# A change to a kernel

A Trainium2 kernel in raw Bass. Each change is traced through the code before it is run; then its result is given, and at the end why.

## The inputs

From the reference program:

~~~python
D_MODEL = 2048
BATCH = 1
SEQ = 512
DEPTH = 1
MEM_LEN = 256
A_HEADS = 6
A_HEAD_DIM = 128
A_KV_RANK = 256
IDX_HEADS = 16
IDX_DIM = 64
TOPK_MAX = 256
Q_BLOCK = 128
B_HEADS = 12
B_KV_HEADS = 2
B_HEAD_DIM = 64
WINDOW = 128
BAND_BLOCK = 128
C_HEADS = 4
C_HEAD_DIM = 128
NUM_BUCKETS = 32
MAX_DISTANCE = 128
EPS = 1e-6
A_WIDTH = A_HEADS * A_HEAD_DIM
B_WIDTH = B_HEADS * B_HEAD_DIM
B_KV_WIDTH = B_KV_HEADS * B_HEAD_DIM
C_WIDTH = C_HEADS * C_HEAD_DIM
N_BRANCH = 3
IN_SIZES = (A_WIDTH, A_KV_RANK, IDX_HEADS * IDX_DIM, IDX_DIM, IDX_HEADS, A_WIDTH,
            B_WIDTH, B_KV_WIDTH, B_KV_WIDTH, B_WIDTH,
            C_WIDTH, C_WIDTH,
            N_BRANCH * D_MODEL)
IN_COLS = sum(IN_SIZES)
HEAD_DIM = 64
MIX_WIDTH = D_MODEL
N_HEADS_A = (MIX_WIDTH // 2) // HEAD_DIM
N_HEADS_B = (MIX_WIDTH // 2) // HEAD_DIM
WIDTH_A = N_HEADS_A * HEAD_DIM
WIDTH_B = N_HEADS_B * HEAD_DIM
IN_WIDTH = 4 * WIDTH_A + 4 * WIDTH_B
T5_MAX_DISTANCE = 1024
GRID_W = 64
NA_ROWS = 8
def setup_inputs(seed=0):
    out = dict(first_inputs(seed))
    for name, value in second_inputs(seed + 1).items():
        if name != "x":
            out[name + "_2"] = value
    return out
def setup_inputs(seed=0):
    import zlib
    import numpy as np
    out = dict(_drawn_inputs(seed))
    spreads = {}
    factors = {'norm_g': 4.299,
     'kv_norm_g': 8.0,
     'idx_k_ln_g': 7.492,
     'idx_k_ln_b': 8.0,
     'q_norm_a': 8.0,
     'k_norm_a': 8.0,
     'q_norm_b': 8.0,
     'k_norm_b': 8.0,
     'sinks_b': 27.52,
     'mem_norm_g': 8.0,
     'q_norm_c': 8.0,
     'k_norm_c': 8.0,
     'gate_bias': 8.0,
     't5_bias_2': 7.757,
     'na_rpb_2': 6.154,
     'ln_bias_2': 2.842}
    for name, (base, spread) in spreads.items():
        noise = np.random.default_rng([zlib.crc32(name.encode()), seed]).standard_normal(out[name].shape)
        drawn = base * np.exp(spread * noise) if base else spread * noise
        out[name] = __import__('jax').numpy.asarray(drawn.astype(out[name].dtype))
    for name, factor in factors.items():
        out[name] = (out[name] * factor).astype(out[name].dtype)
    return out
~~~

## The kernel

This version passes the check below. Parts that the changes do not touch are left out, as marked.

~~~python
from contextlib import ExitStack
import numpy as np
import concourse.bass as bass
from concourse import mybir
F32 = mybir.dt.float32
F32R = mybir.dt.float32r
ACT = mybir.ActivationFunctionType
ALU = mybir.AluOpType
AX = mybir.AxisListType
P = 128
D, T, MEM = 2048, 512, 256
KT = D // P
TB = T // P
GC = 256
CK = 8
# ... lines 16 to 27 left out
G_IQ, G_Q, G_GATE, G_MIX = 8, 12, 20, 28
G_UP, G_WO, G_IN2, G_OUT2 = 52, 60, 68, 100
N_GROUPS = 108
G_S0, G_S1 = G_Q + 2, G_MIX
C_S0 = 2 * G_S0
# ... lines 33 to 73 left out
def constants():
# ... lines 75 to 85 left out
    for half in range(2):
        pick[[32 * half, 64 + 32 * half], half] = 1.0
# ... lines 88 to 97 left out
def build_kernel(nc, wst, xt_in, mem_in, par_in, con_in, pos_in, tab1_in, tab2_in, rpb_in, lng_in, lnb_in, out):
    out_v = out.rearrange("a (b p) d -> (a b) p d", p=P)
    x_d = nc.dram_tensor("x_d", [KT, P, T], F32).ap()
# ... lines 101 to 118 left out
    with ctx:
# ... lines 120 to 124 left out
        def sb_at(name, shape, at, dt=F32):
            return nc.alloc_sbuf_tensor_at(name, shape, dt, offset=at)
        def sem(name):
            return ctx.enter_context(nc.semaphore(name))
        KB = 1024
        W_AT, RA, RB, Y = region(48 * KB), region(64 * KB), region(64 * KB), region(0)
        w_raw = [sb_at(f"w_raw{i}", [P, CK * GC], W_AT + 8 * KB * i) for i in range(2)]
        w_hi = [sb_at(f"w_hi{i}", [P, CK * GC], W_AT + 8 * KB * (2 + i), F32R) for i in range(2)]
        w_lo = [sb_at(f"w_lo{i}", [P, CK * GC], W_AT + 8 * KB * (4 + i), F32R) for i in range(2)]
        act_a = [sb_at(f"act_a{i}", [P, KT, T], RA + 32 * KB * i, F32R) for i in range(2)]
        act_b = [sb_at(f"act_b{i}", [P, KT, T], RB + 32 * KB * i, F32R) for i in range(2)]
        o_raw = sb_at("o_raw", [P, KT, T], RB + 32 * KB)
        x_raw = sb_at("x_raw", [P, KT, T], RB + 32 * KB)
        mem_t = [sb_at(f"mem_t{i}", [P, KT, MEM], RB + 16 * KB * i, F32R) for i in range(2)]
        mem_raw = sb_at("mem_raw", [P, 8, 2 * MEM], Y)
        pos = sb_at("pos", [97, ROW_A + ROW_B + ROW_2], RB)
        rows_1a = sb_at("rows_1a", [HEADS_A, ROW_A], RB + 24 * KB)
        rows_1b = sb_at("rows_1b", [ITEMS_B, 2 * ROW_B], RB + 27 * KB)
# ... lines 143 to 146 left out
        raw_m = w_raw + [sb_at(f"raw_m{i}", [P, CK * GC], RA + 8 * KB * i) for i in range(2)]
        hi_m = w_hi + [sb_at(f"hi_m{i}", [P, CK * GC], RA + 16 * KB + 8 * KB * i, F32R) for i in range(2)]
        lo_m = w_lo + [sb_at(f"lo_m{i}", [P, CK * GC], RA + 48 * KB + 8 * KB * i, F32R) for i in range(2)]
        ik_hi_w = sb_at("ik_hi_w", [P, CK * GC], RB + 8 * KB, F32R)
        ik_lo_w = sb_at("ik_lo_w", [P, CK * GC], RB + 16 * KB, F32R)
        o = 32 * KB
        ckv_t = [sb_at(f"ckv_t{i}", [P, 2, T], RB + o + 4 * KB * i, F32R) for i in range(2)]
        ckv_n = sb_at("ckv_n", [P, TB, 256], RB + o + 8 * KB)
        ckv_f = sb_at("ckv_f", [P, 2, T], RB + o + 12 * KB)
        bkv_n = sb_at("bkv_n", [P, TB, 256], RB + o + 16 * KB)
        kb_n = sb_at("kb_n", [P, TB, 2, 2, 64], RB + o + 20 * KB)
        ik_n = sb_at("ik_n", [P, TB, 80], RB + o + 24 * KB)
        ik_f = sb_at("ik_f", [80, T], RB + o + 26 * KB)
        ik_d = sb_at("ik_d", [P, TB, 2, 64], RB + o + 26 * KB)
        kt_b = sb_at("kt_b", [P, 2, T], RB + o + 12 * KB)
        kt_a = sb_at("kt_a", [P, HEADS_A, T], RB + o)
        mem_kn = sb_at("mem_kn", [P, 2, C_W], Y + 8 * KB)
        mem_vn = sb_at("mem_vn", [P, 2, C_W], Y + 12 * KB)
        k_nat = sb_at("k_nat", [P, TB, A_W], RB)
        v_nat = sb_at("v_nat", [P, TB, A_W], RB + 12 * KB)
        kt_c = sb_at("kt_c", [P, HEADS_C, MEM], RB + o + 20 * KB)
        sq_w = sb_at("sq_w", [P, 1024], RB + o + 28 * KB)
        score = sb_at("score", [P, TB, T], RB)
        qb1 = [sb_at(f"qb1{i}", [P, T], RB + 8 * KB + 2 * KB * i) for i in range(2)]
        kb1 = [sb_at(f"kb1{i}", [P, T], RB + 12 * KB + 2 * KB * i) for i in range(2)]
        vb1 = [sb_at(f"vb1{i}", [P, TB, P], RB + 16 * KB + 2 * KB * i) for i in range(2)]
        gb1 = [sb_at(f"gb1{i}", [P, T], RB + 20 * KB + 2 * KB * i) for i in range(2)]
        iq_hi = [sb_at(f"iq_hi{i}", [P, T], RB + o + 2 * KB * i, F32R) for i in range(2)]
        iq_lo = [sb_at(f"iq_lo{i}", [P, T], RB + o + 2 * KB * (2 + i), F32R) for i in range(2)]
        ik_parts = [sb_at(f"ik_part{i}", [P, T], RB + o + 2 * KB * (4 + i), F32R) for i in range(2)]
        bb1 = [sb_at(f"bb1{i}", [P, 2 * ROW_B - P], RB + 24 * KB + 3 * KB * i) for i in range(2)]
        qkvg = [[sb_at(f"qkvg{i}{c}", [P, T], RA + 2 * KB * (4 * i + c), F32R if c < 2 else F32) for c in range(4)]
                for i in range(2)]
        qk_lo_a = [[sb_at(f"qk_lo_a{i}{c}", [P, T], Y + 2 * KB * (2 * i + c), F32R) for c in range(2)] for i in range(2)]
        qk_lo_n = [[sb_at(f"qk_lo_n{i}{c}", [P, T], RA + (16, 60)[i] * KB + 2 * KB * c, F32R) for c in range(2)] for i in range(2)]
        q_raw = [sb_at(f"q_raw{i}", [P, T], RA + (24, 22)[i] * KB) for i in range(2)]
        b2 = [sb_at(f"b2_{i}", [P, 896], RA + (16, 56)[i // 2] * KB + 3584 * (i % 2)) for i in range(4)]
        nl = [sb_at(f"nl{i}", [P, 8, 64], RA + 24 * KB + 2 * KB * i) for i in range(2)]
        nb = [sb_at(f"nb{i}", [P, 4, 8, 32], (RA + 28 * KB if i < 2 else Y) + 4 * KB * (i % 2)) for i in range(4)]
        v_tok_a = [sb_at(f"v_tok_a{i}", [P, 4, P], RA + 36 * KB + 2 * KB * i) for i in range(2)]
        v_tok_n = [sb_at(f"v_tok_n{i}", [P, 4, 2, P], RA + (40, 36)[i] * KB) for i in range(2)]
        flip = sb_at("flip", [P, 4, 256], Y + 16 * KB)
        flip_a = [flip, sb_at("flip_a1", [P, 4, 256], RA + 40 * KB)]
        flip_n = [flip, sb_at("flip_n1", [P, 4, 256], RA + 56 * KB)]
        prob2_t = [sb_at(f"prob2_t{i}", [P, 4, 256], RA + 48 * KB + 4 * KB * i) for i in range(2)]
        th_2 = sb_at("th_2", [P, 2, T], RA + 44 * KB)
        z = sb_at("z", [P, TB, D], RA)
        ln_g = sb_at("ln_g", [P, D], RA + 32 * KB)
        ln_b = sb_at("ln_b", [P, D], RA + 40 * KB)
        w_hi_x = [sb_at("w_hi_x0", [P, CK * GC], RA + 48 * KB, F32R), sb_at("w_hi_x1", [P, CK * GC], Y, F32R)]
        w_lo_x = [sb_at("w_lo_x0", [P, CK * GC], RA + 56 * KB, F32R), sb_at("w_lo_x1", [P, CK * GC], Y + 8 * KB, F32R)]
        last_hi_w = [w_hi[0], w_hi_x[0], w_hi_x[1], w_hi[1]]
        last_lo_w = [w_lo[0], w_lo_x[0], w_lo_x[1], w_lo[1]]
        stage = [sb_at(f"stage{i}", [P, 2, T], Y + 4 * KB * i) for i in range(2)]
        prob = sb_at("prob", [P, 4, T], Y + 8 * KB)
        prob1_t = sb_at("prob1_t", [P, 4, 256], Y + 16 * KB)
        prob1_tk = [sb_at(f"prob1_tk{i}", [P, 4, P], RB + (30, 62)[i] * KB) for i in range(2)]
        flip_1 = [sb_at(f"flip_1{i}", [P, 4, 256], RB + 52 * KB + 4 * KB * i) for i in range(2)]
        o_st = [sb_at(f"o_st{i}", [P, T], Y + 20 * KB + 2 * KB * i) for i in range(2)]
        rbc = sb_at("rbc", [P, T], Y + 16 * KB)
        rdiag = sb_at("rdiag", [P, TB, P], Y + 18 * KB)
        tr_h = [sb_at(f"tr_h{i}", [P, T], Y + 2 * KB * i) for i in range(4)]
        sq_q = sb_at("sq_q", [P, 2, T], Y + 8 * KB)
        ssq_rows = sb_at("ssq_rows", [P, 256], W_AT + 44 * KB)
# ... lines 211 to 220 stand in the diff
        m_acc = sb_at("m_acc", [P, 2, T], Y + 12 * KB)
        m_tmp = sb_at("m_tmp", [P, 2, T], Y + 16 * KB)
        xr = [sb_at(f"xr{i}", [P, 2, T], Y + 8 * KB + 4 * KB * i) for i in range(2)]
        x1_flip = [sb_at(f"x1_flip{i}", [P, 2, T], Y + 16 * KB + 4 * KB * i) for i in range(2)]
        xw = [sb_at(f"xw{i}", [P, 4, T], Y + 8 * KB + 8 * KB * i) for i in range(2)]
        s0 = Y + 24 * KB
        params = sb_at("params_sb", [P, N_PAR], s0)
        con = sb_at("con", [P, N_CON], s0 + 512)
        s1 = s0 + 512 + 4 * N_CON + 64
        s1 = -(-s1 // 64) * 64
        small_at = [s1]
        def small(name, shape):
            n = 4
            for d in shape[1:]:
                n *= d
            t = sb_at(name, shape, small_at[0])
            small_at[0] += -(-n // 32) * 32
            return t
        tab1 = small("tab1", [97, 18])
        tab2 = small("tab2", [97, 16])
        ssq = small("ssq", [P, 8])
        rstd = small("rstd", [P, 8])
        ssk = small("ssk", [P, 24])
        rsk = small("rsk", [P, 24])
        stats = small("stats", [P, TB, 6])
        st_z = small("st_z", [P, TB, 24])
        mv = small("mv", [P, TB, 2])
        half_b = small("half_b", [P, 48])
        kqg = small("kqg", [P, 3])
        iw = small("iw", [P, TB * 16])
        ik_t = small("ik_t", [P, T])
        ssq_q = small("ssq_q", [P, 128])
        rq = small("rq", [P, 128])
        mx = small("mx", [P, 4, 2])
        nmx = small("nmx", [P, 4, 2])
        rs = small("rs", [P, 4, 2])
        es = small("es", [P, 4, 2])
        neg_sink = small("neg_sink", [P, HEADS_B])
# ... lines 259 to 290 left out
        IQ0 = KT + 1
        pb_s, pe_s, brow_out = sem("bias_psum_and_w_part_used"), sem("bias_copied_and_first_quarter_copied"), sem("brow_out")
# ... lines 293 to 295 left out
        sp_t, sp_c, sp_o = sem("special_transposed"), sem("special_normed"), sem("special_out")
        kv_psum, kv_act, kv_dve = sem("kv_psum"), sem("kv_act"), sem("kv_dve")
        kst_k, kst_v = sem("k_stored"), sem("v_stored")
# ... lines 299 to 301 left out
        pt_used, q1_s, qv_s, q3_read, gc_s = pb_s, pe_s, rows_s, rd_s, rb_s
        X0, SQ0, PB0, ROWS0, RD0 = 16, 12, 6, 2, 1
# ... lines 304 to 327 left out
        x_stored, xq_loaded = ol_s[0:4], ol_s[4:6]
# ... lines 329 to 366 left out
        def rows_t(pe, s, kts, act, banks, first_k=0, last_k=KT - 1):
            for kt in kts:
                for n in range(2):
                    k = CK * s + kt
# ... lines 371 to 373 left out
        def rows_kt(pe, s, kt, act, blocks, width, banks, w):
            k = CK * s + kt
            for b in range(blocks):
                last = mm3(pe, bank[banks[b]][:, 0:width], act[0][:, k, b * P:(b + 1) * P],
                           act[1][:, k, b * P:(b + 1) * P], wt(w_hi[s], kt, 0, width, w),
                           wt(w_lo[s], kt, 0, width, w), start=(k == 0), stop=(k == KT - 1))
            return last
        def group_rows(pe, g, act, blocks, width, banks, w=GC, between=None):
            for s in range(2):
                chunk_ready(pe, 2 * g + s)
                for kt in range(CK):
# ... lines 385 to 402 left out
        def evac_act(step, half):
            return 2 * step + (52 + half)
        def evac_dve(step, half):
            return 2 * step + (28 + half)
# ... lines 407 to 428 left out
        WINDOW_PIECES = [(cb, w, max(32 * w - s, 0), min(32 * w + 32 - s, 32), max(s, 32 * w) % 32)
                         for cb, s in enumerate(BLK_START) for w in range(2) if s < 32 * w + 32 and s + 32 > 32 * w]
# ... lines 431 to 521 left out
        def _(pe):
# ... lines 523 to 527 left out
            def wide_kt(c, kt, act, blocks, banks):
                k = 4 * (c % 4) + kt
                for b in range(blocks):
                    last = mm3(pe, bank[banks[b]][:], act[0][:, k, b * P:(b + 1) * P], act[1][:, k, b * P:(b + 1) * P],
                               wt((hi_m[c % 4] if c < 8 else w_hi[c % 2]), kt, 0, 512, 512),
                               wt((lo_m[c % 4] if c < 8 else w_lo[c % 2]), kt, 0, 512, 512),
                               start=(k == 0), stop=(k == KT - 1))
# ... lines 535 to 604 left out
            def ik_half(c, hi, lo):
                chunk_ready(pe, c)
                for kt in range(CK):
                    k = CK * (c - C_IK) + kt
                    last = mm3(pe, bank[2][0:80, :], wt(hi, kt, 0, 80, 80), wt(lo, kt, 0, 80, 80),
                               act_a[0][:, k, :], act_a[1][:, k, :], start=(k == 0), stop=(k == KT - 1))
# ... lines 611 to 622 left out
            for kind in range(2):
                chunk_ready(pe, C_KVUP + kind)
                for b in range(TB):
# ... lines 626 to 631 left out
                    for half in range(2):
                        for kt in range(2):
                            last = mm3(pe, bank[KV_BANK[u % 2] + half][:, 0:384], ckv_t[0][:, kt, b * P:(b + 1) * P],
                                       ckv_t[1][:, kt, b * P:(b + 1) * P], wt(w_hi[kind], kt, half * 384, 384, A_W),
                                       wt(w_lo[kind], kt, half * 384, 384, A_W), start=(kt == 0), stop=(kt == 1))
# ... lines 637 to 652 left out
            def turn_keys(blocks):
                pe.wait_ge(sp_c, 3)
                for b in blocks:
                    pe.wait_ge(sp_o, 3 + max(b - 1, 0))
# ... lines 657 to 660 left out
            def proj(g, banks, between=None):
                wait_read(g - 2)
                for c in range(2):
                    chunk_ready(pe, 2 * g + c)
                    rows_t(pe, c, range(CK), act_a, banks).then_inc(chunk_used, 1)
                    if c == 0 and between:
                        between()
            def x_part(c, i, h, j):
                k = CK * c + j
                if i in (0, 1, 6):
                    return act_a[h][:, k + (4 if i else 0), 256 * (i == 6):256 * (i == 6) + 256]
                return t_x[c][(3, 0, 1, 2)[i - 2]][h][:, j, :]
            def quarter_group(g, between=None):
                wait_read(g - 2)
                for c in range(2):
                    n = 2 * g + c - C_S0
                    for i in range(7):
# ... lines 678 to 688 left out
                        for j in range(4):
                            for m, (l, r) in enumerate(((0, 0), (1, 0), (0, 1))):
# ... lines 691 to 693 left out
                        last.then_inc(pt_used if i < 6 else chunk_used, 1)
                    if c == 0 and between:
                        between()
            def turn_mem_keys():
                pe.wait_ge(sp_c, 4)
                pe.wait_ge(sp_o, 6)
# ... lines 700 to 704 left out
            def ssq(i, s):
# ... lines 706 to 708 left out
                for half in range(2):
                    for n in range(2):
                        r = 64 * n + 32 * half
                        last = pe.matmul(bank[4][r:r + 32, 0:256], con[:, at:at + 32], sq_q[:, n, 256 * half:256 * half + 256],
# ... lines 713 to 728 left out
            pe.wait_ge(sp_o, 8)
# ... lines 730 to 735 left out
            for g in range(G_GATE + 2, G_S1):
# ... lines 737 to 753 left out
            def idx_units(t, par):
                pe.wait_ge(i_rel, 6 * t + 6)
                for j in range(3):
                    tb = 3 - j
                    for n, (q, k) in enumerate(((iq_hi, 0), (iq_lo, 0), (iq_hi, 1))):
                        for e in range(2):
                            half = slice(64 * e, 64 * e + 64)
                            ins = pe.matmul(bank[2 + 3 * e + j][:, 0:P * (tb + 1)], q[par][half, tb * P:(tb + 1) * P],
                                            ik_parts[k][half, 0:P * (tb + 1)], start=(n == 0), stop=(n == 2))
# ... lines 763 to 781 left out
            def qk(kind, it, k, q, kk):
                tb = tb_of(k)
                if kind == "B":
                    c0 = BAND0(k)
                    for e in range(2):
                        half = slice(64 * e, 64 * e + 64)
                        pe.matmul(logit1(kind, k, e)[:, 256 * (k % 2) + c0:256 * (k % 2) + 256], q[half, tb * P:(tb + 1) * P],
                                  kk[half, (tb - 1) * P + c0:(tb + 1) * P], start=True, stop=True)\
# ... lines 790 to 843 left out
            def up_group(j, first=False):
                for s in range(2):
                    chunk_ready(pe, 2 * j + (2 * G_UP + s))
                    for kt in range(CK):
                        k = CK * s + kt
# ... lines 849 to 859 left out
                        if k == CK - 1:
# ... lines 861 to 863 left out
            def parts_split(pe, k, parts, before):
                for n, (k0, k1) in enumerate(parts):
# ... lines 866 to 890 left out
            def qk2(kind, step, cc, par):
# ... lines 892 to 894 left out
                def keys(t, half):
                    if kind == "A2":
                        return t[half, :]
                    return t[half, :].rearrange("p (r c) -> p r c", c=64)[:, :, BLK_START[cc]:BLK_START[cc] + 32]
                for n, (q, k) in enumerate(((q_h, k_h), (q_l, k_h), (q_h, k_l))):
                    for e in range(2):
                        half = slice(64 * e, 64 * e + 64)
                        ins = pe.matmul(logit_bank(kind, step, cc, e)[:, off:off + w], q[half, c * P:(c + 1) * P], keys(k, half),
# ... lines 903 to 976 left out
            def y_split(pe, k):
                for n, (k0, k1) in enumerate(PARTS_2):
# ... lines 979 to 981 left out
            def out_products(n_out, s, c, kts, blocks):
                for kt in kts:
                    k = CK // 2 * c + kt
                    if n_out == 0:
                        y_split(pe, k)
                    for b in blocks:
                        for n, (l, r) in enumerate(((0, w_hi), (1, w_hi), (0, w_lo))):
                            last = pe.matmul(bank[4 * s + b][:], act_b[l][:, k, b * P:(b + 1) * P],
                                             wt(r[c % 2], kt, 0, 2 * GC, 2 * GC),
                                             start=(k == 0 and n == 0), stop=(k == KT - 1 and n == 2),
# ... lines 992 to 1014 left out
            def out_group(n_out, s):
# ... lines 1016 to 1019 left out
                for c in range(4):
# ... lines 1021 to 1026 left out
                    out_products(n_out, s, c, range(CK // 2), range(2 if early else 0, TB)).then_inc(chunk_used, 1)
# ... lines 1028 to 1030 left out
            for b in range(TB):
# ... lines 1032 to 1037 left out
                for c in range(4):
                    if b == 0:
                        chunk_ready(pe, 2 * G_OUT2 + 12 + c)
                    for kt in range(CK // 2):
                        k = CK // 2 * c + kt
                        for n, (l, r) in enumerate(((0, last_hi_w), (1, last_hi_w), (0, last_lo_w))):
                            last = pe.matmul(dst[:], act_b[l][:, k, b * P:(b + 1) * P], wt(r[c], kt, 0, 2 * GC, 2 * GC),
                                             start=False, stop=(k == KT - 1 and n == 2),
# ... lines 1046 to 1048 left out
        def _(act):
# ... lines 1050 to 1087 left out
            def tr_hi(i):
                act.wait_ge(th_s, i + 1)
                if i == KT // 2:
# ... lines 1091 to 1173 left out
            for b in range(4):
                act.wait_ge(x_stored[b], 64)
# ... lines 1176 to 1189 left out
                act.activation(sq_q[:, 1, :], bank[4 * s + 1][:], ACT.Square).then_inc(ev_act, 1)
            def x_sum_hi(c, n):
                act.wait_ge(xs_t, X0 + 4 * c + n + 1)
                copy(t_x[c][n][0][:], x_raw_t[c][n][:]).then_inc(xs_hi, 1)
            def part_w_hi(c, parts):
                n = c - C_S0
                for i in parts:
                    if i < 3:
                        act.wait_ge(w_loaded[c % 2], 8 * (c - c % 2) - 16)
                    else:
                        act.wait_ge(ws_s, X0 + 4 * n + i - 2)
                    if n == 0:
                        act.wait_ge(chunk_used, c - 1 if i < 4 else c)
                    elif i < 6:
                        act.wait_ge(pt_used, PB0 + 6 * (n - 1) + i + 1)
                    else:
                        act.wait_ge(chunk_used, c)
                    copy(pt_w[i][0][:], w_part(c, i)).then_inc(pt_hi if i < 6 else hi_ready, 1)
            def quarters_first(g):
                summed(g)
                i, s = (g - G_Q) // 2, g % 2
                if g < G_GATE:
                    act.wait_ge(staged_out[s], 16 * i + 48)
                else:
                    act.wait_ge(qssq, 9)
                    act.wait_ge(ev_dve, g - 1)
                copy((stage[s] if g < G_GATE else gate_c)[:, 0, 256:512], quarter(g, 0)).then_inc(q1_s, 1)
            def quarters_out(g):
                if g < G_GATE:
                    act.wait_ge(qssq, g - G_Q + 1)
                    act.wait_ge(ev_dve, g)
                    act.activation(sq_q[:], stage[g % 2][:], ACT.Square).then_inc(ev_act, 1)
                else:
                    act.wait_ge(gc_s, RD0 + g - G_GATE + 1)
                    act.activation(th_g[:], gate_c[:], ACT.Tanh, scale=0.5).then_inc(ev_act, 1)
            split_hi(act, 2 * G_Q + 1, 1)
            for n in range(4):
                x_sum_hi(0, n)
            split_hi(act, 2 * G_Q + 2, 0)
# ... lines 1229 to 1234 stand in the diff
            def mix_out(g, i, par, t0):
                summed(g)
                act.wait_ge(staged_out[par], 8 * (g - par) - 48)
                for n in range(2):
                    act.activation(stage[par][:, n, :], bank[n][:], ACT.Tanh, scale=0.5,
                                   bias=half_b[:, bass.ds(4 * i + (2 * t0 + 2 * par + n), 1)])\
                        .then_inc((mix_h, ev_act)[n], 1)
            def idx_query_hi(i, par):
                act.wait_ge(iq_loaded[par], 16 * i + 16)
                copy(iq_hi[par][:], qb1[par][:]).then_inc(tt_s, 1)
            for g in range(G_S0, G_S1):
                part_w_hi(2 * g + 1, range(7))
                if g + 1 < G_S1:
                    part_w_hi(2 * g + 2, range(6))
                else:
                    act.wait_ge(pt_used, PB0 + 6 * (2 * G_S1 - 1 - C_S0) + 2)
                    split_hi(act, 2 * G_S1, 0)
                    act.wait_ge(pt_used, PB0 + 6 * (2 * G_S1 - 1 - C_S0) + 5)
                    copy(ik_parts[0][:], ik_t[:]).then_inc(tt_s, 1)
                    idx_query_hi(0, 0)
                quarters_first(g)
                if g + 1 < G_S1:
                    part_w_hi(2 * g + 2, range(6, 7))
                quarters_out(g)
                if g == G_GATE + 1:
                    act.wait_ge(rq_s, 1)
                    act.activation(ssq_q[:], rq[:], ACT.Sqrt).then_inc(rt_s, 1)
            act.wait_ge(ev_dve, G_S1 - 1)
            def idx_act(i, last=False):
                for par in range(2):
                    g, t = 2 * i + (G_MIX + par), 2 * i + par
                    for e in range(2):
                        for j in range(3):
                            ui = 6 * t + (6 + 3 * e + j)
                            w = P * (4 - j)
                            act.wait_ge(i_psum, 6 * t + (7 + 2 * j + e))
                            act.wait_ge(i_acc, ui - 2)
                            act.activation(prob[:, j, 0:w], bank[2 + 3 * e + j][:, 0:w], ACT.Relu).then_inc(i_rel, 1)
                        split_hi(act, 2 * g + (1 + e), 1 - e)
                    if not (last and par):
                        idx_query_hi(i + par, 1 - par)
                    mix_out(g, i, par, 0)
            with act.Fori(0, 3) as i:
                idx_act(i)
            idx_act(3, last=True)
            def exp(kind, it, k, sink=None):
                u = 4 * it + k
                act.wait_ge(m_ready, u + 1)
                if kind == "B":
                    for e in range(2):
                        c0 = 256 * e + BAND0(k)
                        act.activation(prob[:, k, c0:256 * e + 256], prob[:, k, c0:256 * e + 256], ACT.Exp,
                                       bias=nmx[:, k, e:e + 1], accum_out=rs[:, k, e:e + 1])
                    for e in range(2):
                        last = act.activation(es[:, k, e:e + 1], sink[:, e:e + 1], ACT.Exp, bias=nmx[:, k, e:e + 1])
                    last.then_inc(e_ready, 1)
                else:
                    w = width_of(kind, k)
                    act.activation(prob[:, k, 0:w], prob[:, k, 0:w], ACT.Exp, bias=nmx[:, k, 0:1],
# ... lines 1294 to 1424 left out
        def _(dve):
# ... lines 1426 to 1451 left out
            def tr_scale(i):
                dve.wait_ge(rbc_s, 1)
                if i >= 4:
                    dve.wait_ge(tt_s, i - 3)
                    dve.wait_ge(tl_s, i - 3)
                    dve.wait_ge(x_stored[i % 4], 16 * (i // 4))
# ... lines 1458 to 1495 left out
            for i in range(KT):
                if i + 1 < KT:
                    tr_scale(i + 1)
                if i == KT // 2:
# ... lines 1500 to 1512 left out
            for n, (k, q, dim) in enumerate((("k_b", 0, 64), ("k_c", 6, 128), ("k_a", 10, 128))):
# ... lines 1514 to 1571 left out
            def keys_out(blocks):
                for b in blocks:
# ... lines 1574 to 1577 left out
                    scaled(kt_a[:, 4:6, cols], bank[bk + 1][:, 0:256].rearrange("p (h t) -> p h t", t=P), kqg[:, 2:3])\
                        .then_inc(sp_o, 1)
# ... lines 1580 to 1615 left out
            for b in range(4):
                dve.wait_ge(x_stored[b], 64)
# ... lines 1618 to 1622 left out
                    last = scaled(c, c, rsk[:, 6 * b + h:6 * b + h + 1])
            last.then_inc(sp_c, 1)
            dve.wait_ge(sp_t, 3)
            dve.tensor_scalar(ik_t[:], bank[6][:], pcol("ik_g"), pcol("ik_b"), ALU.mult, ALU.add).then_inc(sp_o, 2)
            split_lo(dve, 2 * G_IQ + 4, 0)
            dve.wait_ge(sp_t, 4)
            for kv in range(2):
                last = scaled(kt_b[:, kv, :], bank[4 + kv][:], kqg[:, 0:1])
            last.then_inc(sp_o, 1)
            dve.wait_ge(ev_act, 5)
            sum_sq(mem_kn[:].rearrange("p b (h d) -> p (b h) d", d=P), 8, P)
            means(8, P)
            split_lo(dve, 2 * G_IQ + 5, 1)
            iq_out(G_IQ + 1, 1)
            inverse(5, 8)
            for b in range(2):
                for h in range(HEADS_C):
                    c = mem_kn[:, b, h * P:(h + 1) * P]
                    last = scaled(c, c, rsk[:, 4 * b + h:4 * b + h + 1])
            last.then_inc(sp_c, 1)
            split_lo(dve, 2 * G_IQ + 6, 0)
            keys_out((0, 1))
            split_lo(dve, 2 * G_IQ + 7, 1)
            iq_out(G_IQ + 2, 0)
            split_lo(dve, 2 * G_IQ + 8, 0)
            keys_out((2, 3))
            iq_out(G_IQ + 3, 1)
            def mem_keys_out():
                dve.wait_ge(sp_t, 9)
                for n in range(2):
                    last = scaled(kt_c[:, 2 * n:2 * n + 2, :], bank[4 + n][:].rearrange("p (h t) -> p h t", t=MEM), kqg[:, 1:2])
                last.then_inc(sp_o, 1)
            def q_out(s):
                summed(G_Q + s)
                dve.wait_ge(staged_out[s], 48)
                dve.wait_ge(qsq, s + 1)
                dve.tensor_copy(stage[s][:, 0, :], bank[3 * s][:])
                dve.wait_ge(ev_act, G_Q + s)
                dve.tensor_copy(stage[s][:, 1, :], bank[4 * s + 1][:]).then_inc(ev_dve, 1)
# ... lines 1662 to 1672 stand in the diff
            def x_sum_lo(c, n):
                dve.wait_ge(xs_t, X0 + 4 * c + n + 1)
                dve.wait_ge(xs_hi, SQ0 + 4 * c + n + 1)
                dve.tensor_tensor(t_x[c][n][1][:], x_raw_t[c][n][:], t_x[c][n][0][:].bitcast(F32), ALU.subtract).then_inc(xs_lo, 1)
            def part_w_lo(c, parts):
                for i in parts:
                    if i < 6:
                        dve.wait_ge(pt_hi, SQ0 + 6 * (c - C_S0) + i + 1)
                    else:
                        dve.wait_ge(hi_ready, c + 1)
                    dve.tensor_tensor(pt_w[i][1][:], w_part(c, i), pt_w[i][0][:].bitcast(F32), ALU.subtract)\
                        .then_inc(pt_lo if i < 6 else lo_ready, 1)
            def quarters(g):
                n = g - G_S0
                dst = (stage[g % 2] if g < G_GATE else gate_c)
                p1, left, right = dst[:, 0, 256:512], slice(0, 256), slice(256, 512)
                dve.wait_ge(q1_s, PB0 + n + 1)
                dve.tensor_tensor(dst[:, 0, left], quarter(g, 1), p1, ALU.add)
                dve.tensor_tensor(dst[:, 1, left], quarter(g, 5), p1, ALU.add).then_inc(qv_s, 1)
                dve.wait_ge(qv_s, ROWS0 + 4 * n + 1)
                dve.tensor_tensor(p1, quarter(g, 3), dst[:, 1, left], ALU.add).then_inc(qv_s, 1)
                dve.tensor_tensor(dst[:, 1, right], quarter(g, 4), dst[:, 1, left], ALU.add).then_inc(qv_s, 1)
                dve.wait_ge(qv_s, ROWS0 + 4 * n + 2)
                dve.tensor_tensor(p1, quarter(g, 6), p1, ALU.add).then_inc(q3_read, 1)
                dve.wait_ge(qv_s, ROWS0 + 4 * n + 3)
                dve.tensor_tensor(dst[:, 1, left], dst[:, 1, right], quarter(g, 2), ALU.subtract).then_inc(qv_s, 1)
                dve.wait_ge(qv_s, ROWS0 + 4 * n + 4)
                dve.tensor_tensor(dst[:, 1, right], quarter(g, 3), dst[:, 1, right], ALU.add)\
                    .then_inc(ev_dve if g < G_GATE else gc_s, 1)
            def gate_out(g):
                dve.wait_ge(staged_out[g % 2], 16 * ((g - G_GATE) // 2) + 112)
                dve.wait_ge(ev_act, g)
                dve.scalar_tensor_tensor(out=stage[g % 2][:], in0=th_g[:], scalar=1.0, in1=gate_c[:],
                                         op0=ALU.add, op1=ALU.mult).then_inc(ev_dve, 1)
            def sums_of_squares():
                dve.wait_ge(qssq, 10)
                rows = bank[4][:, 256:512].rearrange("p (b n h c) -> p b n h c", b=2, n=2, h=2)
                means = rq[:].rearrange("p (h b n c) -> p h b n c", b=2, n=2, h=2)
                for h in range(2):
# ... lines 1712 to 1726 left out
            part_w_lo(C_S0, range(7))
# ... lines 1728 to 1731 left out
            for g in range(G_S0, G_S1):
                part_w_lo(2 * g + 1, range(7))
                if g + 1 < G_S1:
                    part_w_lo(2 * g + 2, range(6))
                else:
                    dve.wait_ge(chunk_used, 2 * G_S1 - 1)
                    dve.memset(score[:], 0.0).then_inc(zero_s, 1)
                    dve.wait_ge(pt_used, PB0 + 6 * (2 * G_S1 - 1 - C_S0) + 4)
                    split_lo(dve, 2 * G_S1, 0)
# ... lines 1741 to 1749 left out
                if g + 1 < G_S1:
# ... lines 1751 to 2132 left out
            def rows_out(n_out):
                for c in range(1 if n_out else 4, 5):
                    if 4 * n_out + c < 13:
                        split_lo(dve, 2 * G_OUT2 + 4 * n_out + c, c % 2)
                if n_out == 2:
                    for c in range(13, 16):
                        last_split_lo(c)
                dve.wait_ge(chunk_used, 2 * G_OUT2 + 4 * n_out + 4)
                cols = slice(512 * n_out, 512 * n_out + 512)
                dve.wait_ge(xr_loaded[min(n_out, 1)], 80)
                for b in range(TB):
                    last = dve.scalar_tensor_tensor(out=z[:, b, cols], in0=z[:, b, cols], scalar=ALPHA,
                                                    in1=bank[4 * (n_out % 2) + b][:], op0=ALU.mult, op1=ALU.add)
                last.then_inc(ev_dve, 1)
                dve.wait_ge(ev_dve, EV_DVE_OUT + n_out + 1)
                for b in range(TB):
                    last = dve.bn_stats(st_z[:, b, 6 * n_out:6 * n_out + 6], z[:, b, cols])
                last.then_inc(st_s, 1)
            for n_out in range(3):
                rows_out(n_out)
            dve.wait_ge(ln_loaded, 32)
            for b in range(TB):
                dve.wait_ge(blk_done, b + 1)
                dve.bn_stats(st_z[:, b, 18:24], bank[4 + b][:]).then_inc(st_s, 1)
                dve.wait_ge(st_s, b + 4)
                dve.bn_aggr(mv[:, b, :], st_z[:, b, :]).then_inc(ln_s, 1)
                dve.wait_ge(ln_s, 2 * b + 1)
                dve.tensor_scalar(rsk[:, b:b + 1], mv[:, b, 1:2], LN_EPS, None, ALU.add).then_inc(ln_e, 1)
                dve.scalar_tensor_tensor(out=z[:, b, 0:1536], in0=z[:, b, 0:1536], scalar=mv[:, b, 0:1],
                                         in1=ln_g[:, 0:1536], op0=ALU.subtract, op1=ALU.mult)
                dve.scalar_tensor_tensor(out=z[:, b, 1536:2048], in0=bank[4 + b][:], scalar=mv[:, b, 0:1],
                                         in1=ln_g[:, 1536:2048], op0=ALU.subtract, op1=ALU.mult).then_inc(ln_m, 1)
                dve.wait_ge(rt2_s, b + 6)
                dve.reciprocal(rsk[:, b:b + 1], ssk[:, b:b + 1]).then_inc(ln_s, 1)
                dve.wait_ge(ln_s, 2 * b + 2)
                dve.wait_ge(ln_m, b + 1)
                for c0, c1 in OUT_PIECES[b]:
                    dve.scalar_tensor_tensor(out=z[:, b, c0:c1], in0=z[:, b, c0:c1], scalar=rsk[:, b:b + 1],
                                             in1=ln_b[:, c0:c1], op0=ALU.mult, op1=ALU.add).then_inc(ln_v, 1)
# ... lines 2172 to 2180 stand in the diff
                pool.dma_start(v_d[6 + h, :, 0:256].rearrange("p (b c) -> p b c", c=P),
# ... lines 2182 to 2187 stand in the diff
            for j in range(ITEMS_B):
                pool.dma_start(v_d[j].rearrange("p (b c) -> p b c", c=P),
                               bkv_n[:, :, 64 + 64 * (j // 3):192 + 64 * (j // 3)]).then_inc(kst_v, 16)
            pool.wait_ge(kv_act, 8)
            pool.wait_ge(kv_dve, 8)
            for h in range(HEADS_A):
                pool.dma_start(v_d[10 + h].rearrange("p (b c) -> p b c", c=P),
                               v_nat[:, :, h * P:(h + 1) * P]).then_inc(kst_v, 16)
            def iq_store(g):
                pool.wait_ge(ev_act, g)
                pool.wait_ge(ev_dve, g)
                pool.dma_start(iq_d[2 * (g - G_IQ):2 * (g - G_IQ) + 2].rearrange("n p t -> p n t"), stage[g % 2][:])\
                    .then_inc(staged_out[g % 2], 16)
            pool.wait_ge(pe_s, 6)
            iq_store(G_IQ)
            bias_rows(rows_a, rows_1a[:])
            pool.wait_ge(sp_o, 3)
            for j in range(ITEMS_B):
# ... lines 2206 to 2222 stand in the diff
                s1, s3, s2, s4 = s_sum
                pool.wait_ge(w_loaded[c % 2], 8 * (c - c % 2) - 16)
                for i, (dst, l, r, op) in enumerate(((s1, a21, a22, ALU.add), (s3, a11, a21, ALU.subtract),
                                                     (s2, s1[:], a11, ALU.subtract), (s4, a12, s2[:], ALU.subtract))):
                    if i < 3 and n:
                        pool.wait_ge(pt_lo, SQ0 + 6 * (n - 1) + i + 4)
                    elif n:
                        pool.wait_ge(lo_ready, c)
                    if i >= 2:
                        pool.wait_ge(ws_s, X0 + 4 * n + 2 * i - 3)
                    pool.tensor_tensor(dst[:], l, r, op).then_inc(ws_s, 1)
            def proj_store(g):
                dst, i = (q_d, g - G_Q) if g < G_GATE else (g_d, g - G_GATE)
# ... lines 2236 to 2248 stand in the diff
                pool.dma_start(k_d[6 + h, :, 0:256], kt_c[:, h, :]).then_inc(kst_k, 16)
            proj_store(G_Q)
            w_sums(C_S0)
            w_sums(C_S0 + 1)
            proj_store(G_Q + 1)
            for g in range(G_S0, G_S1):
                for c in (2 * g + 2, 2 * g + 3):
                    if g + 1 < G_S1:
                        w_sums(c)
                if g + 1 == G_S1:
                    pool.wait_ge(chunk_used, 2 * G_S1 - 1)
                    for par in range(2):
                        pool.wait_ge(staged_out[par], 48)
                    for par in range(2):
                        pool.dma_start(qb1[par][:], iq_d[par]).then_inc(iq_loaded[par], 16)
                proj_store(g)
            for s in range(2):
                pool.wait_ge(staged_out[s], 176)
            def mix_store(g, i, par, t0):
                pool.wait_ge(ev_act, g)
                pool.nop(nofuse=True)
                pool.dma_start(mix_d[2 * i + (t0 + par)], stage[par][:].rearrange("p n t -> p (n t)")).then_inc(staged_out[par], 16)
            def load_item(n, par):
                pool.dma_start(qb1[par][:], q_d[n]).then_inc(it_loaded[par], 16)
                pool.dma_start(kb1[par][:], k_d[n]).then_inc(it_loaded[par], 16)
                pool.dma_start(vb1[par][:].rearrange("p a b -> p (a b)"), v_d[n].rearrange("(j a) t -> a j t", j=4)).then_inc(it_loaded[par], 16)
                pool.dma_start(gb1[par][:], g_d[n]).then_inc(it_loaded[par], 16)
            def load_c(n, par):
                pool.dma_start(qb1[par][:], q_d[n]).then_inc(it_loaded[par], 16)
                pool.dma_start(kb1[par][:, 0:MEM], k_d[n, :, 0:MEM]).then_inc(it_loaded[par], 16)
                pool.dma_start(vb1[par][:, 0:2, :].rearrange("p a b -> p (a b)"), v_d[n, :, 0:2 * P].rearrange("(j a) t -> a j t", j=4)).then_inc(it_loaded[par], 16)
                pool.dma_start(gb1[par][:], g_d[n]).then_inc(it_loaded[par], 16)
            def shifted(rows, h, at, width, row_step):
                L = rows.shape[2]
                return bass.AP(rows, at + h * (COPIES * L), [[L - row_step, 8], [L - 1, 16], [1, width]])
            def bias_b(j, par):
                pool.dma_start(bb1[par][:], shifted(rows_b, j, 127, 2 * ROW_B - P, 16)).then_inc(b_loaded[par], 16)
            def bias_a(h, par):
                pool.dma_start(bb1[par][:, 0:T], shifted(rows_a, h, 127, T, 16)).then_inc(b_loaded[par], 16)
            def iq_step(i, par, load=True):
                t = 2 * i + par
# ... lines 2290 to 2297 left out
            pool.wait_ge(brow_out, 64)
# ... lines 2299 to 2486 left out
            for n, (c0, c1) in enumerate(((0, T), (T, 3 * T))):
# ... lines 2488 to 2492 left out
def chunks_of(w):
    n = w.shape[1] // GC
    return w.reshape(2, CK, P, n, GC).transpose(3, 0, 2, 1, 4).reshape(2 * n, P, CK * GC)
def wide_chunks(w):
    n = w.shape[1] // 512
    return w.reshape(4, CK // 2, P, n, 512).transpose(3, 0, 2, 1, 4).reshape(4 * n, P, CK * GC)
def padded(w):
    return np.pad(w, ((0, 0), (0, 0), (0, CK * GC - w.shape[2])))
def weight_stream(a):
# ... lines 2502 to 2504 left out
    ik = np.concatenate([i_k, i_w], 1).reshape(2, CK, P, 80).transpose(0, 2, 1, 3).reshape(2, P, CK * 80)
# ... lines 2506 to 2524 left out
def kernel(**inputs):
# ... lines 2526 to 2529 left out
    arrays = {
        "wst": weight_stream(a), "x_t": a["x"][0].T.reshape(KT, P, T), "mem_t": a["mem"][0].T.reshape(8, 2, P, MEM).transpose(0, 2, 1, 3).reshape(8, P, 2 * MEM), "params": parameters(a),
# ... lines 2532 to 2542 left out
~~~

## The check

Each version is built for the chip and then run in the instruction-level simulator with its race detector on. The run must end, and the outputs must be finite and agree with the reference within bounds. A version can fail by a data race, a semaphore race, a deadlock, NaN or inf, wrong values, a read of memory that it has not written, or a refusal by the build. The simulator fills memory that was never written with NaN and refuses most reads of bytes that still belong to an earlier tile.

## Change 1, to the kernel above

~~~diff
--- before.py
+++ after.py
@@ -211,10 +211,12 @@
         pt_w = [[sb_at(f"pt_w{i}{h}", [P, 4, P], W_AT + at * KB + 2 * KB * h, F32R) for h in range(2)]
                 for i, at in enumerate(SLOT_KB)]
         s_sum = [sb_at(f"s_sum{i}", [P, 4, P], Y + 16 * KB + 2 * KB * i) for i in range(4)]
-        t_x = [[[sb_at(f"t_x{i}{n}{h}", [P, 4, 256], RB + 32 * KB * i + 8 * KB * n + 4 * KB * h, F32R) for h in range(2)]
+        X_HOMES = ((3, 4, 5, 6, 7), (3, 4, 6, 7, 5))
+        x_home = lambda name, i, u, dt=F32: sb_at(f"{name}{i}{u}", [P, 4, 256], RB + 32 * KB * i + 4 * KB * u, dt)
+        x_raw_q = [[x_home("x_raw_q", i, u) for u in X_HOMES[i][0:4]] for i in range(2)]
+        x_raw_t = [[x_home("x_raw_t", i, u) for u in (0, 1, 2)] + [x_raw_q[i][3]] for i in range(2)]
+        t_x = [[[x_home("t_xh", i, X_HOMES[i][n if n < 3 else 4], F32R), x_home("t_xl", i, n if n < 3 else X_HOMES[i][3], F32R)]
                 for n in range(4)] for i in range(2)]
-        x_raw_q, x_raw_t = [[[sb_at(f"{name}{i}{n}", [P, 4, 256], RB + 32 * KB * i + 8 * KB * n + 4 * KB * h) for n in range(4)]
-                             for i in range(2)] for h, name in enumerate(("x_raw_q", "x_raw_t"))]
         gate_c = sb_at("gate_c", [P, 2, T], Y + 8 * KB)
         th_g = sb_at("th_g", [P, 2, T], Y + 12 * KB)
         mixg = sb_at("mixg", [P, 3, 2, T], Y)
@@ -1229,6 +1231,8 @@
             split_hi(act, 2 * G_Q + 3, 1)
             q_out(0)
             for n in range(4):
+                if n == 3:
+                    act.wait_ge(kst_k, 256)
                 x_sum_hi(1, n)
             part_w_hi(C_S0, range(7))
             q_out(1)
@@ -1662,11 +1666,11 @@
             def x_sums(c):
                 (b11, b12, b22, b21), (t1, t3, t2, t4) = x_raw_q[c], x_raw_t[c]
                 dve.wait_ge(xq_loaded[c], 64)
+                if c:
+                    dve.wait_ge(kst_k, 192)
                 dve.tensor_tensor(t1[:], b12[:], b11[:], ALU.subtract).then_inc(xs_t, 1)
                 dve.tensor_tensor(t3[:], b22[:], b12[:], ALU.subtract).then_inc(xs_t, 1)
                 dve.wait_ge(xs_t, X0 + 4 * c + 1)
-                if c:
-                    dve.wait_ge(kst_k, 256)
                 dve.tensor_tensor(t2[:], b22[:], t1[:], ALU.subtract).then_inc(xs_t, 1)
                 dve.wait_ge(xs_t, X0 + 4 * c + 3)
                 dve.tensor_tensor(t4[:], t2[:], b21[:], ALU.subtract).then_inc(xs_t, 1)
@@ -2172,9 +2176,11 @@
         @block.gpsimd
         def _(pool):
             pool.memset(warm[:], 0.0).then_inc(warm_s, 1)
-            for i in range(KT):
+            def x_store(i):
                 pool.wait_ge(th_s, i + 1)
                 pool.dma_start(x_d[i], tr_h[i % 4][:]).then_inc(x_stored[i % 4], 16)
+            for i in range(4):
+                x_store(i)
             pool.wait_ge(ev_act, 5)
             pool.wait_ge(ev_dve, 6)
             for h in range(HEADS_C):
@@ -2182,6 +2188,8 @@
                                mem_vn[:, :, h * P:(h + 1) * P]).then_inc(kst_v, 16)
             for n, done in enumerate(staged_out + o_out + x1_out + y_out + flip_stored + prob1_loaded):
                 pool.dma_start(first_d[n:n + 1, :], con_in[n:n + 1, 0:16]).then_inc(done, 16)
+            for i in range(4, KT):
+                x_store(i)
             def bias_rows(dst, src):
                 pool.dma_start(dst.ap(), src.unsqueeze(1).to_broadcast(list(dst.shape))).then_inc(brow_out, 16)
             pool.wait_ge(ev_dve, 7)
@@ -2206,17 +2214,27 @@
                 pool.dma_start(k_d[j], kt_b[:, j // 3, :]).then_inc(kst_k, 16)
             iq_store(G_IQ + 1)
             bias_rows(rows_b, rows_1b[:])
+            def x_quarters(c, ns):
+                for n in ns:
+                    k, half = ((0, 0), (0, 1), (1, 1), (1, 0))[n]
+                    a = CK * c + 4 * k
+                    pool.dma_start(x_raw_q[c][n][:], x_d[a:a + 4, :, 256 * half:256 * half + 256].rearrange("n p t -> p n t"))\
+                        .then_inc(xq_loaded[c], 16)
+            for b in range(4):
+                pool.wait_ge(x_stored[b], 64)
+            pool.wait_ge(kst_v, 256)
+            pool.wait_ge(kst_k, 96)
+            x_quarters(1, range(3))
+            pool.wait_ge(brow_out, 32)
+            x_quarters(0, range(4))
             iq_store(G_IQ + 2)
             bias_rows(rows_2d, rows_2[:])
+            pool.wait_ge(sp_o, 5)
+            x_quarters(1, range(3, 4))
             pool.wait_ge(sp_o, 7)
             for h in range(HEADS_A):
                 pool.dma_start(k_d[10 + h], kt_a[:, h, :]).then_inc(kst_k, 16)
             iq_store(G_IQ + 3)
-            def x_quarters(c):
-                for n, k, half in ((1, 0, 1), (0, 0, 0), (2, 1, 1), (3, 1, 0)):
-                    a = CK * c + 4 * k
-                    pool.dma_start(x_raw_q[c][n][:], x_d[a:a + 4, :, 256 * half:256 * half + 256].rearrange("n p t -> p n t"))\
-                        .then_inc(xq_loaded[c], 16)
             def w_sums(c):
                 n = c - C_S0
                 a11, a12, a21, a22 = w_quarters(c)
@@ -2236,13 +2254,7 @@
                 pool.wait_ge(ev_act, g)
                 pool.wait_ge(ev_dve, g)
                 pool.dma_start(dst[2 * i:2 * i + 2].rearrange("n p t -> p n t"), stage[g % 2][:]).then_inc(staged_out[g % 2], 16)
-            pool.wait_ge(kst_v, 256)
             pool.wait_ge(brow_out, 48)
-            for b in range(4):
-                pool.wait_ge(x_stored[b], 64)
-            x_quarters(0)
-            pool.wait_ge(kst_k, 192)
-            x_quarters(1)
             bias_rows(rows_n, rpb_in.rearrange("h r c -> h (r c)"))
             pool.wait_ge(sp_o, 8)
             for h in range(HEADS_C):
~~~

### Trace

1. Hunks in order.
 - Buffers: eight 4 KiB units per half at RB + 32 KB·i. The `x_raw_q`, `x_raw_t` and `t_x` names get new units.
 - ACT: `kst_k` 256 is awaited before `x_sum_hi(1, 3)`.
 - DVE `x_sums(1)`: a wait for 192 before `t1` replaces the wait for 256 before `t2`.
 - Pool: four `x_store` calls, then the mem_vn and `first_d` DMAs, then the other twelve stores.
 - Pool: `x_quarters` moves earlier and splits (c=1 n 0..2, c=0 n 0..3, c=1 n 3), with waits on `x_stored`, `kst_v` 256, `kst_k` 96, `brow_out` 32 and `sp_o` 5.
 - Pool: the late block loses its waits on `kst_v` 256, `x_stored` and `kst_k` 192.

2. Unit map. For i=0, q is (3,4,5,6), t is (0,1,2,6), hi is (3,4,5,7) and lo is (0,1,2,6). For i=1, q is (3,4,6,7), t is (0,1,2,7), hi is (3,4,6,5) and lo is (0,1,2,7). All units end at 32 KB, so no region grows.

3. Do the sums read anything already overwritten? The tuple order is b11, b12, b22, b21.
 - hi 0 lands on b11 after `xs_t` +1, when t1, its only reader, is done.
 - hi 1 lands on b12 after +2, when t1 and t3 are done.
 - hi 2 lands on b22 after +3, when t2 is done.
 - hi 3 goes to a unit holding none of them.
 - t4 = t2 − b21 writes b21's unit through an equal pattern, so each element is read before it is replaced.
 - lo n replaces t n through an equal pattern, gated by `xs_hi`.

 The reordered DMA tuple `((0, 0), (0, 1), (1, 1), (1, 0))` gives b11, b12, b22, b21 at n = 0..3, as the old list did. Values agree.

4. Loads into half 1, n 0..2 (units 3, 4, 6). Unit 3 (o+12..16) holds `kt_b`, whose six stores give `kst_k` 96. The wait stands before any `kt_a` store is issued, so 96 can only mean those six. Unit 4 holds `bkv_n`; `kst_v` 256 is the full count of 4+6+6 stores. Unit 6 holds `ik_n`, `ik_f` and `ik_d`. Pool has seen `sp_o` 3, which follows the `ik_t` evacuation (+2) and the kt_b one (+1), so PE's transpose of ik is over. Other readers of `ik_n` are in lines left out.

5. n = 3 goes to unit 7 (`sq_w`, o+28..32). `sp_o` 5 is the second of `keys_out((0, 1))`, after DVE's `sum_sq(mem_kn...)`. The printed lines show no later use of `sq_w`. The two portions raise `xq_loaded[1]` to 64 in total, and DVE awaits all 64, so the split is harmless.

6. Half 0. Units 3..5 are `v_nat`, covered by 256. Unit 6 (24..28 KB) is `rows_1a` and the head of `rows_1b`, covered by `brow_out` 32, with exactly two such DMAs issued. `rows_2` is declared in lines left out. Its DMA is now issued after these loads, and ACT later writes unit 7 with no printed wait on `brow_out` 48. Whether `rows_2` lies there cannot be told.

7. Can the split x stores hang? `tr_scale(8)` awaits `x_stored[0]` ≥ 32, hence `x_store(4)`, which now follows Pool's waits for `ev_act` 5 and `ev_dve` 6. If those counts were reached only after the DVE transpose loop, this would be a cycle. The places that raise them lie in lines left out (1458 to 1512 and 1091 to 1173), so this stays a risk. With the evacuations earlier, stores 0..3 free the slots for `tr_scale(4)` to `tr_scale(7)` and nothing blocks.

8. `kst_k` in the new order. The increments come from Pool DMAs: six `kt_b` stores (to 96), six `kt_a` (to 192) and four `kt_c` (to 256). DVE's new line `dve.wait_ge(kst_k, 192)` protects t1, t3 and t2, written to units 0, 1 and 2 of half 1 (o+0..12), which is exactly `kt_a`. Must 192 mean that `kt_a` is stored? Only if no `kt_c` store can be in flight beside an unfinished `kt_a` store.

9. Pool after the `kt_a` stores: `iq_store(G_IQ + 3)`, `pool.wait_ge(brow_out, 48)`, `bias_rows(rows_n, ...)`, `pool.wait_ge(sp_o, 8)`, then the `kt_c` stores. The former `pool.wait_ge(kst_k, 192)` in that stretch is gone, and none of the remaining waits covers a `kt_a` store. `sp_o` 8 comes from `mem_keys_out`, which waits on `sp_t` 9, and PE's `turn_mem_keys` waits on `sp_c` 4 and `sp_o` 6. No link to completed key stores appears.

10. Could DVE's order keep `kt_c` out, with `mem_keys_out` after `x_sums(1)`? The earlier version waited for 256 inside `x_sums(1)`. That count needs the `kt_c` stores, which need `sp_o` 8 from `mem_keys_out`. As it passed, `mem_keys_out` stands before `x_sums(1)`, assuming the unseen call order is unchanged. So when DVE reaches the 192 wait, `kt_c` stores may already be running beside `kt_a` ones.

11. The Trainium skill's page on DMA says that two DMAs in flight sharing one semaphore can satisfy a threshold through the later one's early engine completions, and that DMAs issued in order do not complete in order. Here 96 + five whole `kt_a` stores (80) + a partial sixth + some of `kt_c`'s +1s make 192 while part of `kt_a` is still being read. DVE would then overwrite it. The 192 wait can thus be met by different increments. ACT's wait for 256 is the full total and is sound: unit 5 (`kt_c`) is free then.

12. New `x_store` position: slot i % 4 is reissued only after `tr_scale` sees the earlier store, so those counts stay clean. The `brow_out` 32 and 48 waits stand before the next issue on that semaphore and are also clean.

13. Weighing. The shared-threshold fault on `kst_k` follows from printed lines and the detector would meet it at `x_sums(1)`, together with a possible overwrite of `kt_a`. The possible hang of step 7 and the `rows_2` overlap rest on unseen lines. The forecast is a semaphore race. The main doubt is whether the detector treats stores on one Pool queue as completing in order, in which case the version would pass.

Verdict before the run: it fails with a semaphore race (chance of passing: 33 in 100).

### Result

The version failed with a semaphore race.

~~~text
SemaphoreRace: DVE (I-13478) waits for semaphore $172 k_stored >= 192, which can be met by Pool (I-17527) (incremented it to 112), Pool (I-17528) (incremented it to 128), Pool (I-17529) (incremented it to 144), Pool (I-17530) (incremented it to 160), Pool (I-17531) (incremented it to 176), Pool (I-17532) (incremented it to 192) and also by Pool (I-17531) (incremented it to 176), Pool (I-17532) (incremented it to 192), Pool (I-17539) (incremented it to 208), Pool (I-17540) (incremented it to 224), Pool (I-17541) (incremented it to 240), Pool (I-17542) (incremented it to 256): on hardware the wait may pass after either.
~~~

## Trying a fix

Steps 8 to 11 found it. DVE's `k_stored` >= 192 is meant for the `kt_a` stores (I-17527 to I-17532, 112 to 192); the `kt_c` stores (I-17539 to I-17542, 208 to 256) can replace earlier ones. Pool must see 192 before issuing `kt_c`.

~~~diff
--- before.py
+++ after.py
@@ -2258,4 +2258,5 @@
             bias_rows(rows_n, rpb_in.rearrange("h r c -> h (r c)"))
             pool.wait_ge(sp_o, 8)
+            pool.wait_ge(kst_k, 192)
             for h in range(HEADS_C):
                 pool.dma_start(k_d[6 + h, :, 0:256], kt_c[:, h, :]).then_inc(kst_k, 16)
~~~

Only six `kt_b` and six `kt_a` stores, 192 in all, are issued before Pool's wait, so it is unambiguous and cannot hang. Every `kt_c` increment then follows the ones DVE counts, and 256 remains the full total for ACT. The early quarter loads are kept. The remaining risk is a hidden overlap, chiefly `rows_2` with unit 7 of half 0, whose place is not printed; a pass is still likelier. Chance of passing: 82 in 100.

The patched version failed with a data race.

~~~text
RaceCondition: Single-core race (core 0)
WRITE(ik_part0_113) without proper synchronization with prior op READ(t_xl12_225) which is PE instruction #3602, but this WRITE is only synchronized with PE instructions through #3599.
Prior Instruction I-4428 :  PE Matmult out=[dt.float32@bank7_set+256:[[512, 128], [1, 256]]] in=[dt.float32r@t_xl12_225_set:[[1024, 128], [1, 256]], dt.float32r@pt_w50_190_set:[[512, 128], [1, 128]]] start_tensor_calc=False stop_tensor_calc=False tile_size=(128, 128) tile_position=(0, 0) 
Current Instruction I-11405 : ACT Activation wait:S[bias_psum_and_w_part_used]>=173 out=[dt.float32r@ik_part0_113_set:[[512, 128], [1, 512]]] in=[dt.float32@ik_t_253_set:[[512, 128], [1, 512]], 0, 1, 0] func=ActivationFunctionType.Copy  update:S[x_and_idx_query_hi]++1
~~~

### A second try, on top of the first

The `k_stored` race is gone; a data race that the first try left open shows now. ACT copies `ik_t` into `ik_parts[0]` (I-11405) at o+8 KB, half 1's unit 2. Before the change `t_x[1][1]`'s hi part stood there; now `t_xl12`, the lo part of n = 2, does. `x_part` maps i = 4 to n = 1 and i = 5 to n = 2. In the last chunk, number 27 from `C_S0`, part i brings `pt_used` to 6 + 162 + i + 1. ACT's 173 thus covers i = 4 only, while I-4428 reads `t_xl12` for i = 5. ACT needs 174. That also covers `iq_hi` in unit 0 (i = 3), written afterwards. The printed `score` memset and `qb1` loads wait for the whole preceding chunk, the last reader of half 0.

~~~diff
--- before.py
+++ after.py
@@ -1254,5 +1254,5 @@
                     act.wait_ge(pt_used, PB0 + 6 * (2 * G_S1 - 1 - C_S0) + 2)
                     split_hi(act, 2 * G_S1, 0)
-                    act.wait_ge(pt_used, PB0 + 6 * (2 * G_S1 - 1 - C_S0) + 5)
+                    act.wait_ge(pt_used, PB0 + 6 * (2 * G_S1 - 1 - C_S0) + 6)
                     copy(ik_parts[0][:], ik_t[:]).then_inc(tt_s, 1)
                     idx_query_hi(0, 0)
~~~

174 is reached once PE finishes part 5 of the last chunk, after the last read of `t_xl12`. ACT and DVE have already been asked for that chunk's split weights, so no cycle is visible. DVE's writes to `ik_parts[1]` and `iq_lo` stand in left-out lines and likely follow ACT's copies through `tt_s`. An unseen early reuse of another moved unit, or the `rows_2` overlap, remains the risk; passing is likelier. Chance of passing: 82 in 100.

The patched version passed the check.

The passing run confirms both waits together; neither hunk was shown sufficient alone, and the patched version was not run on a chip. The patch cures both faults and keeps the new buffer map and the early loads. It gives up the overlap of the `kt_c` stores with unfinished `kt_a` stores, by restoring at a later place one Pool wait that the change had dropped. That DVE's writes to `ik_parts[1]` and `iq_lo` follow ACT's copies was a guess at left-out lines. For the first fault, a DVE wait for the full total of 256 in `x_sums(1)` would also be unambiguous; it was not run with the new buffer map.

## Why change 1 failed

The rule for the semaphore, from its message and the Trainium skill's DMA page: DMAs in flight on one semaphore can fill each other's count, and completion is not issue order. A later increment is harmless if it is ordered after the wait, or after the increments that the wait counted. In the kernel before the change Pool's own 192 wait stood before the `kt_c` stores, and DVE waited for the full total. A chip could store overwritten keys.

The rule for the data race: when a buffer takes over bytes, the next writer must be ordered after the last read of the new occupant. ACT's old +5 was enough before the change, because the unit then held a part of `t_x[1][1]`, read at i = 4.

The trace in hindsight. The forecast was right. Steps 9 to 11 decided it: the removed Pool wait, then 96 + 80 + 16 = 192 reachable with `kt_c` increments.

Step 10 rested on an unseen call order; the first message bears it out. The patched version keeps the placement behind steps 6 and 7 and passes, so in the simulator neither the hang nor a fault from a `rows_2` overlap occurs.

The trace missed the second fault, which the run after the first try reported. Step 2 gave the new units, but no step followed unit 2 of half 1 on to its next writer, the copy into `ik_parts[0]`.

To carry over. For an intermediate wait on a DMA semaphore, check that every later increment on it is ordered after the wait, or after the increments that the wait is meant to count; and follow each moved buffer to its last reader and next writer.
